# A change to a kernel

A Trainium2 kernel in raw Bass. Each change is traced through the code before it is run; then its result is given, and at the end why.

## The inputs

From the reference program:

~~~python
D_MODEL = 1024
BATCH = 1
SEQ = 1024
DEPTH = 1
DEC_BATCH = 8
DEC_SEQ = 1
PAST_LEN = 2048
PAGE_SIZE = 128
HEAD_DIM = 64
NSA_HEADS = 8
NSA_GROUPS = 2
HPG = NSA_HEADS // NSA_GROUPS
ROT_DIM = HEAD_DIM // 4
ROPE_THETA = 500000.0
CMP_BLK = 32
CMP_STRIDE = 16
CMP_HID = HEAD_DIM
SLC_BLK = 64
N_SEL = 16
WINDOW = 512
Q_BLK = 128
HG_HEADS = 4
HG_FDIM = 128
HG_IDIM = 128
HG_CHUNK = 64
D_FF = 2816
CONV_W = 3
EPS = 1e-6
NEG = -1e30
NSA_WIDTH = NSA_HEADS * HEAD_DIM
KV_WIDTH = NSA_GROUPS * HEAD_DIM
HG_FWIDTH = HG_HEADS * HG_FDIM
HG_IWIDTH = HG_HEADS * HG_IDIM
IN_SPLITS = (NSA_WIDTH, KV_WIDTH, KV_WIDTH, KV_WIDTH, KV_WIDTH, KV_WIDTH, KV_WIDTH, 3 * NSA_HEADS,
             HG_FWIDTH, HG_FWIDTH, HG_IWIDTH, HG_IWIDTH, D_MODEL, D_MODEL)
N_IN = sum(IN_SPLITS)
kernel_name = 'nsa_hgrn2_gated_hybrid_step'
~~~

The reference program's inputs, by name, type and shape:

~~~text
x_prompt: float32 [1, 1024, 1024]
x_sample: float32 [8, 1, 1024]
cache_cmp_k: float32 [1, 160, 128, 2, 64]
cache_cmp_v: float32 [1, 160, 128, 2, 64]
cache_slc_k: float32 [1, 160, 128, 2, 64]
cache_slc_v: float32 [1, 160, 128, 2, 64]
cache_win_k: float32 [1, 8, 512, 2, 64]
cache_win_v: float32 [1, 8, 512, 2, 64]
state_hgrn: float32 [1, 8, 4, 128, 128]
state_ffn_conv: float32 [1, 8, 2, 2816]
page_table: int32 [8, 16]
c_prompt: float32 [1, 1024]
c_sample: float32 [8, 1024]
ada_w: float32 [1, 1024, 6144]
ada_b: float32 [1, 6144]
norm_attn: float32 [1, 1024]
norm_ffn: float32 [1, 1024]
w_in: float32 [1, 1024, 5400]
q_gain: float32 [1, 64]
k_gain: float32 [1, 3, 64]
cmp_w1: float32 [1, 2, 2048, 64]
cmp_w2: float32 [1, 2, 64, 64]
cmp_pe: float32 [1, 2, 32, 64]
hg_lb: float32 [2, 512]
hg_norm: float32 [1, 128]
w_br_nsa: float32 [1, 512, 1024]
w_br_hg: float32 [1, 512, 1024]
w_out: float32 [1, 1024, 1024]
w_up: float32 [1, 1024, 5632]
conv_w: float32 [1, 3, 2816]
conv_b: float32 [1, 2816]
w_down: float32 [1, 2816, 1024]
~~~

## The kernel

This version passes the check below. Parts that the changes do not touch are left out, as marked.

~~~python
import math
import numpy as np
import concourse.bass as bass
import concourse.mybir as mybir
F32 = mybir.dt.float32
F32R = mybir.dt.float32r
BF16 = mybir.dt.bfloat16
I32 = mybir.dt.int32
U32 = mybir.dt.uint32
U8 = mybir.dt.uint8
ALU = mybir.AluOpType
ACT = mybir.ActivationFunctionType
AX = mybir.AxisListType
P = 128
D = 1024
KT = D // P
SEQ = 1024
NB = 8
TOK = SEQ + NB
TT = SEQ // P
CH = TOK // 3
HD = 64
NH = 8
NG = 2
HPG = NH // NG
# ... lines 26 to 36 left out
NS_S = PAST // SLC + 1
# ... lines 38 to 40 left out
FT = DFF // P
# ... lines 42 to 52 left out
        self.kind, self.t, self.h, self.lo, self.n, self.last = kind, t, h, lo, n, last
# ... lines 54 to 63 left out
        self.before = self.base + self.n
# ... lines 65 to 71 left out
    add = np.zeros((P, 2, P), np.float32)
# ... lines 73 to 107 left out
def allocate(nc):
# ... lines 109 to 126 left out
    s.identb = sb("identb", [P, P], BF16)
    s.ones = sb("ones", [P, P], F32)
    s.add = sb("add", [P, 2, P], BF16)
# ... lines 130 to 139 left out
    s.psall = nc.alloc_psum_tensor("psall", [P, 8 * 512], F32)
    s.ps = [s.psall[:, 512 * i:512 * (i + 1)] for i in range(8)]
    s.stage_sems = []
    def sem(name):
        s.stage_sems.append(nc.alloc_semaphore(name))
# ... lines 145 to 160 left out
def wait(eng, sem, value):
    if not isinstance(value, int) or value > 0:
        eng.wait_ge(sem, value)
# ... lines 164 to 176 left out
def bc(ap, shape):
    return ap.to_broadcast(list(shape))
# ... lines 179 to 186 left out
class Norm:
    def __init__(self, s, name, A, shift, t, lo, sq, logs, rstd, part, banks):
        self.s, self.A, self.shift, self.t, self.lo = s, A, shift, t, lo
        self.sq, self.logs, self.rstd, self.part, self.banks = sq, logs, rstd, part, banks
        self.squared, self.summed, self.rstd_ready = (s.sem(f"{name}_{x}") for x in ("squared", "summed", "rstd"))
        self.scaled, self.hi_ready, self.ready = (s.sem(f"{name}_{x}") for x in ("scaled", "hi", "ready"))
    def square(self, act, k):
        wait(act, self.summed, k - 1)
        act.activation(self.sq[k % 2], self.s.xT[:, k, :], ACT.Square).then_inc(self.squared, 1)
    def sum(self, pe, k):
        pe.wait_ge(self.squared, k + 1)
        for c in range(3):
            last = pe.matmul(self.s.ps[self.banks[c]][:, 0:CH], self.s.ones[:, :], self.sq[k % 2][:, c * CH:(c + 1) * CH],
                             start=(k == 0), stop=(k == KT - 1))
        last.then_inc(self.summed, 1)
    def root(self, act):
        s = self.s
        act.wait_ge(self.summed, KT)
        for c in range(3):
            last = act.activation(self.logs[:, c * CH:(c + 1) * CH], s.ps[self.banks[c]][:, 0:CH], ACT.Ln,
                                  bias=s.eps[:, 0:1], scale=1.0 / D)
        s.act_chain.link(act, last)
        act.activation(self.rstd, self.logs, ACT.Exp, scale=-0.5).then_inc(self.rstd_ready, 1)
        act.wait_ge(self.rstd_ready, 1)
    def take_high(self, act):
        s = self.s
        for k in range(KT):
            act.wait_ge(self.scaled, k + 1)
            act.activation(s.hT[:, k, 0:SEQ], self.t[:, k, 0:SEQ], ACT.Identity,
                           bias=s.mod[:, self.shift + k, 0:1]).then_inc(self.hi_ready, 1)
# ... lines 217 to 235 left out
def stage_modulation(nc, s, T, norm, projections):
# ... lines 237 to 251 left out
    with nc.Block() as block:
        @block.sync
        def _(sp):
# ... lines 255 to 257 left out
            for n in range(PANELS):
                wait(sp, panel_used, n - 3)
# ... lines 260 to 390 left out
class Splits:
    def __init__(self, s):
# ... lines 393 to 401 left out
        self.v_copied, self.v_high, self.v_low = (s.sem(f"v_{n}") for n in ("copied", "high", "low"))
# ... lines 403 to 405 left out
    def lower_keys(self, v, kind, turn):
        v.wait_ge(self.k_round, 2 * turn + 1)
        v.tensor_tensor(self.kx[kind][0:HD, :], self.raw[kind][HD:P, 0:SEQ], self.kx[kind][HD:P, :],
                        ALU.subtract).then_inc(self.k_low_x, 1)
        v.wait_ge(self.k_round, 2 * turn + 2)
        v.wait_ge(self.k_low_x, turn + 1)
        v.tensor_tensor(self.ka[kind][HD:P, :], self.raw[kind][0:HD, 0:SEQ], self.rounded[kind][0:HD, :],
                        ALU.subtract).then_inc(self.k_low_a, 1)
    def place_keys(self, act, kind, turn):
        act.wait_ge(self.k_low_a, turn + 1)
        act.activation(self.ka[kind][0:HD, :], self.rounded[kind][0:HD, :], ACT.Copy).then_inc(self.k_high, 1)
    def packed(self, part):
        heads = self.source[part].rearrange("p c k (g d) -> p (c k) g d", g=NG)
# ... lines 419 to 421 left out
    def high_values(self, act, part):
        act.wait_ge(self.v_copied, 1)
        wait(act, self.v_low, part)
        heads, packed = self.packed(part)
        act.activation(packed[:, :, :, 1, :], heads, ACT.Copy).then_inc(self.v_high, 1)
    def low_values(self, pool, part):
        pool.wait_ge(self.v_high, part + 1)
        heads, packed = self.packed(part)
        pool.tensor_tensor(packed[:, :, :, 0, :], heads, packed[:, :, :, 1, :], ALU.subtract).then_inc(self.v_low, 1)
class CompressInputs:
# ... lines 432 to 453 left out
    def index(self, v):
        ch = self.s.dve_chain
        v.wait_ge(self.paged, 32)
        ch.link(v, v.tensor_copy(self.pages_f, self.pages.bitcast(I32)))
        ch.link(v, v.tensor_scalar(self.pages_f, self.pages_f, float(SUB_PER_PAGE), self.sub[:, 0:1], ALU.mult, ALU.add))
        v.tensor_copy(self.s.gidx[:, :], self.pages_f).then_inc(self.idx_ready, 1)
def stage_token_major(nc, s, T, weights, norm, splits, inputs):
# ... lines 461 to 477 left out
    with nc.Block() as block:
# ... lines 479 to 492 left out
        def _(sp):
# ... lines 494 to 523 left out
            sp.wait_ge(splits.v_low, 2)
# ... lines 525 to 529 left out
            for b in range(3):
                sp.wait_ge(sent[b], 16 * sum((3 if u < 2 * NT else u % NT >= TT - WIN // P)
                                             for u in range(NT, 3 * NT) if u % 3 == b))
        @block.tensor
        def _(pe):
            def turn(u):
# ... lines 536 to 578 left out
        def _(act):
# ... lines 580 to 593 left out
            for u in range(UNITS):
# ... lines 595 to 638 left out
                act.activation(st[0:n, 16:24], st[0:n, 8:16], ACT.Exp, scale=-0.5).then_inc(rstd_ready, 1)
        @block.vector
        def _(v):
# ... lines 642 to 648 left out
            for u in range(3 * NT):
# ... lines 650 to 655 left out
                if g == 0:
                    kinds, heads, gain, out = NG, HPG, 0, qn[u % 3]
                elif g == 1:
                    kinds, heads, gain, out = 2, NG, 1, qn[u % 3]
                else:
                    kinds, heads, gain, out = 1, NG, 3, qn[u % 3]
# ... lines 662 to 667 left out
                v.tensor_reduce(sums, parts(sqt), AX.X, ALU.add).then_inc(summed, 1)
# ... lines 669 to 680 left out
                for kd in range(kinds):
                    row = s.gain[0:n, gain + (kd if g else 0), :].unsqueeze(1)
# ... lines 683 to 700 left out
def stage_compress(nc, s, T, splits, inputs):
# ... lines 702 to 716 left out
    def pipeline(eng, first, second, third):
        first(0, 0, NSUB_P)
        first(0, 1, NSUB_P)
        second(0, 0, NSUB_P)
        first(1, 0, NSUB_S)
        second(0, 1, NSUB_P)
        third(0, 0, NSUB_P)
        first(1, 1, NSUB_S)
        second(1, 0, NSUB_S)
        third(0, 1, NSUB_P)
        with eng.Fori(2, NB + 1) as q:
            first(q, 0, NSUB_S)
            second(q - 1, 1, NSUB_S)
            third(q - 1, 0, NSUB_S)
            first(q, 1, NSUB_S)
# ... lines 732 to 738 left out
    with nc.Block() as block:
# ... lines 740 to 744 left out
        def _(pool):
# ... lines 746 to 748 left out
            for b in range(NB):
                for a, src in enumerate((T["cache_cmp_k"], T["cache_cmp_v"])):
# ... lines 751 to 756 left out
        def _(pe):
# ... lines 758 to 769 left out
            def turn(q, a, n):
                pe.wait_ge(*((prompt_in[a], 16) if isinstance(q, int) and q == 0 else (rows_in[a], 16 * q)))
                for bank in range(4):
                    wait(pe, evac_a if bank % 2 else evac_v, 2 * (2 * q + a - 1) + bank // 2 + 1)
                    for j in range(4):
                        last = pe.transpose(s.ps[bank][:, j * P:j * P + n], rows[a][0:n, 4 * bank + j, :],
                                            s.ident[0:n, 0:n])
                    last.then_inc(turned, 1)
            def mix(q, a, n):
                pe.wait_ge(evac_a, 2 * (2 * q + a) + 2)
                pe.wait_ge(evac_v, 2 * (2 * q + a) + 2)
                wait(pe, summed, 2 * q + a - 1)
                out = view(s.ps[4 + a], 0, NG, P)[:, :, 0:n]
# ... lines 783 to 785 left out
            def make(q, a, n):
                m = n - 1
                pe.wait_ge(gelu, 2 * q + a + 1)
                wait(pe, placed, 2 * q + a - 1)
                for g in range(NG):
# ... lines 791 to 797 left out
            pipeline(pe, turn, mix, make)
        def evacuate(eng, copy, done, banks):
            def run(q, a, n):
                wait(eng, mixed, 2 * q + a - 1)
                for bank in banks:
                    eng.wait_ge(turned, 4 * (2 * q + a) + bank + 1)
                    src = view(s.ps[bank], 0, 2, 2, P)
                    for s2 in range(2):
                        for g in range(NG):
                            last = copy(pairs[a][s2 * HD:(s2 + 1) * HD, g, 2 * bank:2 * bank + 2, 0:n],
# ... lines 808 to 811 left out
        def _(act):
            act.wait_ge(pe_terms, 1)
            def lift_gelu(q, a, n):
                m = n - 1
                act.wait_ge(mixed, 2 * q + a + 1)
                wait(act, summed, 2 * q + a - 1)
                src = view(s.ps[4 + a], 0, NG, P)
                act.activation(lifted[a][0:HD, :, 0:m], src[HD:P, :, 1:n], ACT.Identity,
                               bias=pe_h[0:HD, a:a + 1]).then_inc(lift, 1)
                act.wait_ge(summed, 2 * q + a + 1)
                wait(act, made, 2 * q + a - 1)
# ... lines 823 to 827 left out
        def _(v):
# ... lines 829 to 834 left out
            def add(q, a, n):
                m = n - 1
                v.wait_ge(lift, 2 * q + a + 1)
                wait(v, gelu, 2 * q + a - 1)
                src = view(s.ps[4 + a], 0, NG, P)
                v.tensor_tensor(hid[a][0:HD, :, 0:m], src[0:HD, :, 0:m], lifted[a][0:HD, :, 0:m],
                                ALU.add).then_inc(summed, 1)
            def place(q, a, n):
                m = n - 1
                v.wait_ge(made, 2 * q + a + 1)
                if a == 0:
                    keys = s.kcT.rearrange("p q n -> p (q n)")
                    for g in range(NG):
                        half = slice(g * HD, (g + 1) * HD)
                        last = v.tensor_copy(keys[half, bass.ds(q * P, m)], s.ps[6][half, g * P:g * P + m])
                else:
                    values = s.vc.rearrange("p q n -> p (q n)")
                    last = v.tensor_copy(values[0:m, bass.ds(q * P, P)], s.ps[7][0:m, 0:P])
                last.then_inc(placed, 1)
            pipeline(v, evacuate(v, v.tensor_copy, evac_v, (0, 2)), add, place)
def stage_prompt_attention(nc, s, T, splits):
    PROB = 6656
    prob = view(s.ring, 0, PROB)
    cmp_prob = view(s.ring, PROB, NH, HD)
    kx, ka, values, v_low, k_high = splits.kx, splits.ka, splits.values, splits.v_low, splits.k_high
    split_T = [[s.work_short(1024 * i + 512 * part, 512) for part in range(2)] for i in range(3)]
    cmp_mul = view(s.work, 3072, TT, HD)
    o_low = view(s.work, 3584, 512)
    HALF = TT // 2
    q_split = [[s.work_short(6176 + 1024 * i + 512 * part, HPG, P) for part in range(2)] for i in range(2)]
    cmp_add = view(s.work, 23880, 256).bitcast(BF16).rearrange("p (t n) -> p t n", t=TT)
    cmp_add_f = view(s.ring, 0, TT, HD)
    vc_short = s.work_short(24136, NG, 2, HD)
    top = view(s.work, 24392, 4)
    total = view(s.work, 24396, 4, HPG)
# ... lines 870 to 876 stand in the diff
    vc_high, vc_split = s.sem("a_vc_high"), s.sem("a_vc_split")
    q_high_p, q_high_a, q_low_p, q_low_v = (s.sem(f"a_{n}") for n in ("q_high_p", "q_high_a", "q_low_p", "q_low_v"))
    scored, maxed, exped, inverted, normed = (s.sem(f"a_{n}") for n in ("scored", "maxed", "exped", "inverted", "normed"))
    cmp_masked, cmp_inverted, cmp_normed = s.sem("a_cmp_masked"), s.sem("a_cmp_inverted"), s.sem("a_cmp_normed")
    turned, high_done, low_done, pv = s.sem("a_turned"), s.sem("a_high"), s.sem("a_low"), s.sem("a_pv")
# ... lines 882 to 892 stand in the diff
                keys = ([None] if kind == 2 else []) + list(range(u.lo, t + 1))
                for c in keys:
                    tiles.append((u, c))
                u.last = len(tiles) - 1
                size = HPG * u.n * P
                at = 0 if at + size > PROB else at
                u.at, u.end = at, at + size
                at += size
                u.freed = max([w.last + 1 for w in units if w.at < u.end and u.at < w.end], default=0)
                u.items = ([("cmp", u, 0)] if kind == 2 and g == 0 else []) + [("head", u, j) for j in range(HPG)]
                items += u.items
                units.append(u)
    number = {(kind, u.index, j): i for i, (kind, u, j) in enumerate(items)}
    pair_items = [max(number[x[0], x[1].index, x[2]] for u in units if u.pair == p for x in u.items) for p in range(2 * TT)]
# ... lines 907 to 933 stand in the diff
            sp.dma_start(cmp_add_f, T["c_cmp_add"]).then_inc(masks_in, 16)
            sp.dma_start(cmp_mul, T["c_cmp_mul"]).then_inc(masks_in, 16)
# ... lines 936 to 942 stand in the diff
                pool.tensor_copy(buf[0][half], s.qT[half, :, cols]).then_inc(q_high_p, 1)
# ... lines 944 to 956 stand in the diff
                column = (u.g * HPG + j) * 3 + u.kind
                pool.wait_ge(inverted, heads_before[i] + 1)
                p = probability(u, j)
                pool.tensor_scalar(p, p, recip[:, u.index % 4, j:j + 1], s.gates[:, u.t, column:column + 1],
                                   ALU.mult, ALU.mult).then_inc(normed, 1)
            queries(0)
            queries(1)
            for new, old in ((T["s_wk"], T["cache_win_k"]), (T["s_wv"], T["cache_win_v"])):
# ... lines 965 to 980 stand in the diff
            pool.wait_ge(window_out, 32)
        @block.tensor
# ... lines 983 to 990 stand in the diff
                                  bc(cmp_add[:, u.t, :].unsqueeze(1), (P, HPG, HD)), start=True, stop=False)
                    for h in range(HPG):
                        for g in range(NG):
                            last = pe.matmul(ps[:, 512 * g + h * HD:512 * g + h * HD + NC_P],
                                             s.qT[g * HD:(g + 1) * HD, h, cols],
                                             s.kcT[g * HD:(g + 1) * HD, 0, 0:NC_P], start=False, stop=(h == HPG - 1))
                    last.then_inc(scored, 1)
                    return
                pe.wait_ge(q_low_p, u.pair + 1)
                pe.wait_ge(q_low_v, u.pair + 1)
# ... lines 1001 to 1017 stand in the diff
                u, c = tiles[i]
                if i == u.first:
# ... lines 1020 to 1026 stand in the diff
                else:
                    for j in range(HPG):
                        last = pe.transpose(turn_ps[i % 2][:, j * P:(j + 1) * P],
                                            probability(u, j)[:, (c - u.lo) * P:(c - u.lo + 1) * P], s.ident[:, :])
                last.then_inc(turned, 1)
            def weigh(i):
                u, c = tiles[i]
                pe.wait_ge(low_done, i + 1)
                if i == pair_first[u.pair]:
                    wait(pe, o_done, u.pair - 1)
                rows = NC_P if c is None else P
                if c is None:
                    pe.wait_ge(vc_split, 1)
                    kept = vc_short[0:NC_P, u.g].rearrange("p x d -> p (x d)")
                else:
                    pe.wait_ge(v_low, c // HALF + 1)
                    kept = values[c // HALF][:, c % HALF, u.kind - 1, u.g].rearrange("p x d -> p (x d)")
                for part in range(2):
                    last = pe.matmul(out_ps[u.pair % 2], kept, split_T[i % 3][part][0:rows],
                                     start=(i == pair_first[u.pair] and part == 0),
                                     stop=(i == pair_last[u.pair] and part == 1))
# ... lines 1048 to 1066 stand in the diff
                act.activation(buf[0][other], s.qT[half, :, cols], ACT.Copy).then_inc(q_high_a, 1)
            def exponent(i):
                kind, u, j = items[i]
                act.wait_ge(maxed, i + 1)
                if kind == "cmp":
                    flat = cmp_prob.rearrange("p h n -> p (h n)")
                    act.activation(flat, flat, ACT.Exp).then_inc(exped, 1)
                    return
# ... lines 1075 to 1082 stand in the diff
                rows = NC_P if c is None else P
                act.wait_ge(turned, i + 1)
                wait(act, pv, i - 2)
                act.activation(split_T[i % 3][0][0:rows], turn_ps[i % 2][0:rows, :], ACT.Copy).then_inc(high_done, 1)
            def lower_half(p):
                act.wait_ge(pv, pair_last[p] + 1)
                wait(act, o_done, p)
                act.activation(o_low[0:HD], out_ps[p % 2][HD:P, :], ACT.Copy).then_inc(o_half, 1)
            queries(0)
            queries(1)
            act.activation(vc_short[0:NC_P, :, 1, :], s.vc[0:NC_P, 0, :].rearrange("p (g d) -> p g d", g=NG),
# ... lines 1094 to 1116 stand in the diff
        @block.vector
# ... lines 1118 to 1124 stand in the diff
                    v.wait_ge(scored, pair_items[p - 2] + 1)
                v.tensor_tensor(buf[1][other], s.qT[half, :, cols], buf[0][half], ALU.subtract).then_inc(q_low_v, 1)
            def maximum(i):
                kind, u, j = items[i]
# ... lines 1129 to 1142 stand in the diff
                                bc(most.unsqueeze(3), (P, NG, HPG, HD)), ALU.subtract).then_inc(maxed, 1)
            def invert(i):
                kind, u, j = items[i]
                if kind == "head":
                    v.wait_ge(exped, i + 1)
                    if u.index >= 4:
# ... lines 1149 to 1156 stand in the diff
                ch.link(v, v.reciprocal(cmp_total, cmp_total))
                v.tensor_tensor(cmp_total, cmp_total, gate, ALU.mult).then_inc(cmp_inverted, 1)
            def low_part(i):
                u, c = tiles[i]
                rows = NC_P if c is None else P
                v.wait_ge(high_done, i + 1)
# ... lines 1163 to 1169 stand in the diff
            queries(0)
            queries(1)
            v.wait_ge(masks_in, 32)
            v.tensor_copy(cmp_add, cmp_add_f).then_inc(mask_cast, 1)
# ... lines 1174 to 1198 stand in the diff
def stage_decode_attention(nc, s, T, next_weights):
    ROWS = NB * NH
    BUFS = 4
    buf = [view(s.ring, 2048 * i, 16, P) for i in range(BUFS)]
    of = [(b + 2) % BUFS for b in range(NB)]
    win_keys = [view(s.ring, 512 * b, 4, P) for b in range(NB)]
    win_vals = [view(s.work, 12384 + 512 * b, 4, P) for b in range(NB)]
    SLOTS = 3
    keys_hi = [s.work_short(8256 + 1024 * i, 512) for i in range(SLOTS)]
    keys_lo = [s.work_short(8768 + 1024 * i, 512) for i in range(SLOTS)]
    q_hi, q_lo = s.work_short(11328, NB * 72), s.work_short(24536, NB * 72)
    q_own = view(s.work, 25112, NB * 72)
    rows = view(s.work, X3, 2048)[0:ROWS]
# ... lines 1212 to 1221 left out
    grp = view(s.work, Y + 448, NB * NG)
# ... lines 1223 to 1235 left out
    o_rows = view(s.work, X3, NB, P)[0:NH]
    O = s.psall[0:NH, 0:2 * 512].rearrange("p (b c) -> p b c", c=P)
# ... lines 1238 to 1242 left out
    def source(i):
        return (win_keys[i], 0, s.ps[5]) if i < NB else (buf[of[i // 4 - 2]], 4 * (i % 4), s.ps[i % 4])
    def batch(i):
        return i if i < NB else i // 4 - 2
    with nc.Block() as block:
# ... lines 1248 to 1265 left out
        def _(pool):
            def gather(src, b):
                pool.indirect_dma_start(
                    out=buf[of[b]].rearrange("p t c -> p (t c)"), out_offset=None,
                    in_=src[0].rearrange("n (j t) g d -> (n j) (t g d)", t=CMP_STRIDE),
                    in_offset=bass.IndirectOffsetOnAxis(ap=s.gidx[:, b:b + 1], axis=0)).then_inc(buf_in[of[b]], 16)
            for b in range(NB):
                if b >= 2:
                    pool.wait_ge(turned, 4 * (b - 1))
                gather(T["cache_slc_k"], b)
            for b in range(NB):
# ... lines 1277 to 1280 left out
                gather(T["cache_slc_v"], b)
        @block.tensor
        def _(pe):
# ... lines 1284 to 1290 left out
            def turn(i):
                b = batch(i)
                src, first, _ = source(i)
# ... lines 1294 to 1297 left out
                wait(pe, lo_done, i - 1)
                for k in range(4):
                    last = pe.transpose(s.ps[6 + i % 2][:, k * P:(k + 1) * P], src[:, first + k, :], s.ident[:, :])
                last.then_inc(turned, 1)
            def score(i):
                b = batch(i)
                out = source(i)[2][0:ROWS, :]
                mine = slice(b * ROWS, (b + 1) * ROWS)
                pe.wait_ge(lo_done, i + 1)
                pe.matmul(out, q_hi[:, mine], keys_hi[i % SLOTS], start=(b == 0), stop=False)
                pe.matmul(out, q_hi[:, mine], keys_lo[i % SLOTS], start=False, stop=False)
                pe.matmul(out, q_lo[:, mine], keys_hi[i % SLOTS], start=False, stop=(b == NB - 1)).then_inc(scored, 1)
# ... lines 1310 to 1324 left out
            def to_keys(n, banks, small_at):
                for k in range(n):
                    last = pe.transpose(banks[k // 8][:, (k % 8) * ROWS:(k % 8 + 1) * ROWS],
# ... lines 1328 to 1335 left out
            for i in range(STEPS):
                turn(i)
                if i >= 2:
                    score(i - 2)
# ... lines 1340 to 1345 left out
            score(STEPS - 2)
            score(STEPS - 1)
            head = lambda w, b: w[:, b * NH:(b + 1) * NH]
# ... lines 1349 to 1351 left out
            for b in range(NB):
                pe.matmul(O[:, b, :], head(cmp_pT[0:NC_S], b), s.vc[0:NC_S, 1 + b, :], start=(b % 4 == 0), stop=False,
# ... lines 1354 to 1378 left out
        def _(act):
# ... lines 1380 to 1388 left out
            for i in range(STEPS):
                act.wait_ge(turned, i + 1)
                wait(act, scored, i - SLOTS + 1)
# ... lines 1392 to 1398 left out
        def _(v):
# ... lines 1400 to 1437 left out
            mine, other = bc(imp.unsqueeze(2), (ROWS, NS_S, NS_S)), bc(imp.unsqueeze(1), (ROWS, NS_S, NS_S))
# ... lines 1439 to 1452 left out
            def softmax_start(n, kind):
                new = st[:, 2 + kind:3 + kind]
# ... lines 1455 to 1458 left out
            def softmax_end(n, kind):
                new = st[:, 2 + kind:3 + kind]
# ... lines 1461 to 1480 left out
            after = {1: compressed_rows, 4: compressed_scale, 7: compressed_weights, 11: importance, 12: window_start,
# ... lines 1482 to 1537 left out
def stage_hgrn(nc, s, T, first_weights, next_weights):
# ... lines 1539 to 1543 left out
    X = [view(s.work, 21360, SEQ), view(s.work, 22384, SEQ), view(s.ring, 4096, SEQ)]
# ... lines 1545 to 1562 left out
    diff, exped, x_ready, dec_exped = s.sem("g_diff"), s.sem("g_exped"), s.sem("g_x_ready"), s.sem("g_dec_exped")
    level, picked = s.sem("g_level"), s.sem("g_picked")
# ... lines 1565 to 1583 left out
    with nc.Block() as block:
# ... lines 1585 to 1600 left out
        def _(pool):
            def load_states(h):
                wait(pool, states_out, 32 * h)
                wait(pool, dec_out, h)
# ... lines 1605 to 1609 left out
            def centre(h, u):
                bp = b[h % 2][:, 0:SEQ]
                pool.wait_ge(scanned, h + 1)
                if u in (0, 1, 2):
                    wait(pool, level, OUTS * (h - 1) + 5 + u)
# ... lines 1615 to 1629 left out
                else:
                    pool.wait_ge(oh_done, h + 1)
                    pairs = bp.rearrange("p (b m) -> p b m", m=2)
                    pool.tensor_tensor(X[2][:, 0:SEQ // 2], pairs[:, :, 1], pairs[:, :, 0], ALU.subtract).then_inc(diff, 1)
# ... lines 1634 to 1641 left out
            for n in range(LAST):
# ... lines 1643 to 1654 left out
                elif u == 3:
                    centre(h, 4)
                    pool.wait_ge(dec_in, 32 * (h + 1))
                    pool.tensor_tensor(vb, vb, bc(k[h % 2][:, SEQ:TOK].unsqueeze(2), (P, NB, P)), ALU.mult).then_inc(vb_ready, 1)
                elif u == 4:
                    centre(h, 5)
                    pool.wait_ge(dec_exped, h + 1)
                    pool.tensor_tensor(state, state, bc(dec_d.unsqueeze(2), (P, NB, P)), ALU.mult).then_inc(state_scaled, 1)
# ... lines 1663 to 1677 left out
        def _(pe):
            def project(n):
# ... lines 1680 to 1686 left out
                wait(pe, evac, n - 1)
# ... lines 1688 to 1692 left out
            def decay_level(h, u):
                o = OUTS * h + u
                pe.wait_ge(x_ready, LEVELS * h + u + 1)
                wait(pe, picked, o - 2)
# ... lines 1697 to 1705 left out
            def diagonal(h):
                for half in range(2):
                    o = OUTS * h + LEVELS + half
                    pe.wait_ge(picked, o - 2)
# ... lines 1710 to 1714 left out
            def attend(h, u):
                p = h % 2
                if u <= 6:
                    if u == 3:
                        pe.wait_ge(kd_ready, h + 1)
                        wait(pe, o_read, h)
# ... lines 1721 to 1733 left out
                if u == 7:
# ... lines 1735 to 1740 left out
                    pe.wait_ge(picked, OUTS * (h + 1))
# ... lines 1742 to 1765 left out
        def _(act):
            ch = s.act_chain
            def exponent(h, u):
                x = X[(0, 1, 2, 1, 0, 1, 2)[u]]
                act.wait_ge(diff, 8 * h + (0, 1, 2, 4, 5, 6, 7)[u] + 1)
                if u == 6:
                    act.activation(x[:, 0:SEQ // 2], x[:, 0:SEQ // 2], ACT.Exp).then_inc(exped, 1)
                    return
                m = 64 >> u
                act.activation(early(x, m), early(x, m), ACT.Exp, scale=-1.0)
                act.activation(late(x, m), late(x, m), ACT.Exp).then_inc(exped, 1)
            def evacuate(n):
# ... lines 1778 to 1780 left out
                if kind == 0:
                    if c == 0 and r >= 2:
                        act.wait_ge(diff, 8 * (r - 1))
                    act.activation(b[p][:, cols], src, ACT.Exp, scale=-1.0).then_inc(evac, 1)
# ... lines 1785 to 1789 left out
                else:
                    if c == 0 and r >= 1:
                        wait(act, o_read, r - 1)
                        wait(act, dec_done, r - 1)
# ... lines 1794 to 1796 left out
                    act.activation(k[1 - p][:, cols], src, ACT.Exp, scale=-1.0).then_inc(evac, 1)
                if c == 2 and kind != 1:
# ... lines 1799 to 1801 left out
                    act.activation(x, x, ACT.Exp, scale=-1.0).then_inc(done, 1)
            def attend(h, u):
                p = h % 2
                if u == 0:
                    act.wait_ge(scanned, h + 1)
                    wait(act, state_scaled, h)
                    act.activation(dec_d, b[p][:, SEQ:TOK], ACT.Exp).then_inc(dec_exped, 1)
                if u <= 2:
                    exponent(h, u)
                if u == 2:
                    act.wait_ge(diff, 8 * h + 4)
                    act.activation(X[0], X[0], ACT.Exp, scale=-1.0).then_inc(exped, 1)
                    exponent(h, 3)
                if u == 3:
                    act.wait_ge(level, OUTS * h + 3)
                    act.activation(X[2], b[p][:, 0:SEQ], ACT.Exp).then_inc(exped, 1)
# ... lines 1818 to 1822 left out
                if u == 8:
                    act.wait_ge(dec_sum, h + 1)
                    ch.link(act, act.activation(lnd, s.ps[5][:, NB:2 * NB], ACT.Ln, bias=s.eps[:, 0:1], scale=1.0 / P))
                    act.activation(rstd_d, lnd, ACT.Exp, scale=-0.5).then_inc(rstd_d_ready, 1)
            def square_output(h):
                act.wait_ge(o_ready, h + 1)
                wait(act, o_scaled, h)
# ... lines 1830 to 1834 left out
                act.activation(rstd, lnv, ACT.Exp, scale=-0.5).then_inc(rstd_ready, 1)
            act.preload_act_table_set(SAFE)
            act.wait_ge(lb_sub, 1)
            act.activation(st[:, 8:16], st[:, 8:16], ACT.Exp).then_inc(lb_exp, 1)
# ... lines 1839 to 1850 left out
        def _(v):
# ... lines 1852 to 1854 left out
            pair = st[:, 8:16].rearrange("p (a r) -> p a r", a=2)
# ... lines 1856 to 1861 left out
            v.tensor_tensor(pair, rows, bc(most.unsqueeze(1), (P, 2, 4)), ALU.subtract).then_inc(lb_sub, 1)
# ... lines 1863 to 1889 left out
            def pick(h, u):
                o = OUTS * h + u
                v.wait_ge(level, o + 1)
                wait(v, picked, o)
                m = 64 >> u
                dst = AT.rearrange("p c (b h m) -> p c b h m", h=2, m=m)[:, :, :, 1, :]
                mask = masks[:, u, :].rearrange("p (b m) -> p b m", m=m).unsqueeze(1)
                src = s.ps[2 + o % 3].rearrange("p (c b m) -> p c b m", c=TT, m=m)
                v.copy_predicated(dst, bc(mask, (P, TT, 64 // m, m)), src).then_inc(picked, 1)
            def pick_diagonal(h):
                for half in range(2):
                    o = OUTS * h + LEVELS + half
                    v.wait_ge(level, o + 1)
                    v.wait_ge(picked, OUTS * h + LEVELS)
                    mask = masks[:, 7:9, :].rearrange("p a n -> p (a n)").unsqueeze(1)
                    v.copy_predicated(AT[:, 4 * half:4 * half + 4, :], bc(mask, (P, 4, P)),
                                      view(s.ps[2 + o % 3], 0, 4, P)).then_inc(picked, 1)
            def weigh(h, u):
                p = h % 2
                x = X[(0, 1, 2, 1, 0, 1, 2)[u]]
                v.wait_ge(exped, 9 * h + (0, 1, 2, 4, 6, 7, 8)[u] + 1)
                if u == 6:
                    half = x[:, 0:SEQ // 2]
                    v.tensor_tensor(half, half, late(q[p][:, 0:SEQ], 1)[:, :, 0], ALU.mult).then_inc(x_ready, 1)
                    return
                m = 64 >> u
                v.tensor_tensor(early(x, m), early(x, m), early(k[p][:, 0:SEQ], m), ALU.mult)
                v.tensor_tensor(late(x, m), late(x, m), late(q[p][:, 0:SEQ], m), ALU.mult).then_inc(x_ready, 1)
            def attend(h, u):
# ... lines 1919 to 1923 left out
                if u == 3:
                    v.wait_ge(exped, 9 * h + 4)
                    v.tensor_tensor(X[0], X[0], k[p][:, 0:SEQ], ALU.mult).then_inc(kd_ready, 1)
# ... lines 1927 to 1932 left out
                if u == 4:
                    v.wait_ge(exped, 9 * h + 6)
                    v.tensor_copy(dec, chunks(X[2])[:, :, P - 1])
                    v.tensor_tensor(s.oH[:, h, 0:SEQ], q[p][:, 0:SEQ], X[2], ALU.mult).then_inc(oh_done, 1)
                if u == 6:
                    v.wait_ge(updates, h + 1)
                    wait(v, states_out, 32 * h)
# ... lines 1940 to 2123 left out
def stage_out_projection(nc, s, T, norm):
# ... lines 2125 to 2134 left out
    with nc.Block() as block:
# ... lines 2136 to 2153 left out
        def _(pe):
            for n in range(KT):
# ... lines 2156 to 2168 left out
                for c in range(3 if n else 0):
                    cols = slice(c * CH, (c + 1) * CH)
                    wait(pe, added, 3 * n + c - BANKS + 1)
# ... lines 2172 to 2229 left out
def stage_ffn(nc, s, T, up_weights, norm):
# ... lines 2231 to 2263 left out
    with nc.Block() as block:
# ... lines 2265 to 2365 left out
        def _(act):
# ... lines 2367 to 2370 left out
            def body(g, par, up, down):
                for h in range(2 if up else 0):
# ... lines 2373 to 2384 left out
                    tap, bias = conv[:, bass.ds(2 * FT + f, 1)], conv[:, bass.ds(3 * FT + f, 1)]
                    act.wait_ge(v_read, 3 * f + 1)
                    act.activation(y[:, 0:SEQ], u[:, 2:SEQ + 2], ACT.Identity, scale=tap, bias=bias)
                    act.activation(y[:, SEQ:TOK], tails[:, bass.ds(10 * f + 2, NB)], ACT.Identity, scale=tap,
                                   bias=bias).then_inc(conv_a, 1)
# ... lines 2390 to 2482 left out
def stage_output(nc, s, T):
# ... lines 2484 to 2486 left out
    with nc.Block() as block:
        @block.tensor
        def _(pe):
            for t in range(TT + 1):
                n = rows_of(t)
                for half in range(2):
                    g = 2 * t + half
                    wait(pe, done[half], t - 3)
# ... lines 2495 to 2498 left out
        def copy_half(eng, copy, half):
            for t in range(TT + 1):
                n = rows_of(t)
                eng.wait_ge(turned, 2 * t + half + 1)
                wait(eng, sent[t % 2], 16 * (t // 2))
# ... lines 2504 to 2574 left out
~~~

## The check

Each version is built for the chip and then run in the instruction-level simulator with its race detector on. The run must end, and the outputs must be finite and agree with the reference within bounds. A version can fail by a data race, a semaphore race, a deadlock, NaN or inf, wrong values, a read of memory that it has not written, or a refusal by the build. The simulator fills memory that was never written with NaN and refuses most reads of bytes that still belong to an earlier tile. The race detector takes semaphore waits and drains, with what follows from them, as order. Queue order serves between TensorE's matmuls and transposes, except in the row-tile case below; on another engine it does not order a compute instruction's write after an earlier compute instruction's read, whatever the distance. It also counts as data races, when nothing orders them, two engines on one PSUM bank and 32-partition quadrant, reads included; two matmuls from different row tiles of one tiling mode into one bank and quadrant; and two Pool instructions in which different Q7 cores both read or both write the same 16 partitions, the cores being counted from each operand's start partition. A wait on an engine's compute instruction covers its earlier compute instructions. Most reads of SBUF or PSUM bytes last written under another tensor's name are refused, padding included.

## Change 1, to the kernel above

~~~diff
--- before.py
+++ after.py
@@ -870,7 +870,6 @@
     recip = view(s.work, 24412, 4, HPG)
     cmp_top = view(s.work, 24428, NH)
     cmp_total = view(s.work, 24436, NH)
-    score = [s.psall[:, 1024 * i:1024 * (i + 1)] for i in range(2)]
     turn_ps = [s.ps[4], s.ps[5]]
     out_ps = [s.ps[6], s.ps[7]]
     masks_in, mask_cast, window_out = s.sem("a_masks"), s.sem("a_mask_cast"), s.sem("a_window_out")
@@ -882,11 +881,11 @@
     o_half, o_done, o_moved = s.sem("a_o_half"), s.sem("a_o_done"), [s.sem(f"a_o_moved_{e}") for e in "pav"]
     units, tiles, items = [], [], []
     at = 0
-    for t in range(TT):
+    for turn_t, t in enumerate(reversed(range(TT))):
         for g in range(NG):
             for kind in (1, 2):
                 u = Core()
-                u.t, u.g, u.kind, u.pair = t, g, kind, 2 * t + g
+                u.t, u.g, u.kind, u.pair, u.row = t, g, kind, 2 * turn_t + g, turn_t
                 u.lo = 0 if kind == 1 else max(0, t - WIN // P)
                 u.n = t + 1 - u.lo
                 u.index, u.first = len(units), len(tiles)
@@ -907,27 +906,44 @@
     pair_first = [min(u.first for u in units if u.pair == p) for p in range(2 * TT)]
     pair_last = [max(u.last for u in units if u.pair == p) for p in range(2 * TT)]
     heads_before = [sum(k == "head" for k, _, _ in items[:i]) for i in range(len(items) + 1)]
-    plan = []
-    AHEAD = 7
-    nxt, q_next = 0, 2
-    for i, (u, c) in enumerate(tiles):
-        if q_next < 2 * TT and pair_items[q_next - 2] < nxt:
-            plan.append(("queries", q_next))
-            q_next += 1
-        for k in range(2 * HPG):
-            if nxt == len(items):
-                break
-            new = items[nxt][1]
-            if not (new.index <= u.index or (k < 2 and new.first <= i + AHEAD and new.freed <= i)):
-                break
-            assert new.pair < q_next
-            plan.append(("score", nxt))
-            nxt += 1
-        plan.append(("tile", i))
-    def place(u):
-        return 512 - P * ((u.n + 1) // 2) if u.n > 4 else 0
+    SCORE_BANKS = 4
+    banks, freed_by = [], []
+    bank = 0
+    for i, (kind, u, j) in enumerate(items):
+        size = 1 if kind == "head" and u.n <= 4 else 2
+        bank = 0 if bank + size > SCORE_BANKS else bank
+        freed_by.append(max((w + 1 for w, (b, z) in enumerate(banks) if b < bank + size and bank < b + z), default=0))
+        banks.append((bank, size))
+        bank = (bank + size) % SCORE_BANKS
+    LOOK, SPACE, LEAST, SPARE = 4.0, 1.0, 0.5, 2.0
+    begins = []
+    for i, (kind, u, j) in enumerate(items):
+        later = len(u.items) - 1 - u.items.index(items[i])
+        p = max(u.first - LOOK - later * SPACE, begins[-1] + LEAST if begins else -LOOK * HPG, u.freed - SPARE)
+        begins.append(max(min(p, u.first - 0.1 + 0.0001 * i), u.freed - 0.9))
+    def of_items(name, after, before=None, picked=("cmp", "head")):
+        steps = []
+        for i, (kind, u, j) in enumerate(items):
+            if kind in picked:
+                p = begins[i] + after
+                steps.append((p if before is None else min(p, u.first + before + 0.0001 * i), name, i))
+        return steps
+    def of_tiles(name, after):
+        return [(i + after, name, i) for i in range(len(tiles))]
+    def of_pairs(name, after):
+        return [(pair_last[p] + after, name, p) for p in range(2 * TT)]
+    def of_queries(after):
+        return [(begins[pair_items[p - 2]] + after, "queries", p) for p in range(2, 2 * TT)]
+    def in_order(*steps):
+        return [(name, i) for _, name, i in sorted(sum(steps, []))]
+    def scores_of(i):
+        b, z = banks[i]
+        return s.psall[:, 512 * b:512 * (b + z)]
     def probability(u, j):
         return prob[:, u.at + j * u.n * P:u.at + (j + 1) * u.n * P]
+    def token_cols(p):
+        t = TT - 1 - p // 2
+        return slice(t * P, (t + 1) * P)
     with nc.Block() as block:
         @block.sync
         def _(sp):
@@ -936,7 +952,7 @@
         @block.gpsimd
         def _(pool):
             def queries(p):
-                g, cols, buf = p % 2, slice(p // 2 * P, (p // 2 + 1) * P), q_split[p % 2]
+                g, cols, buf = p % 2, token_cols(p), q_split[p % 2]
                 half = slice(g * HD, (g + 1) * HD)
                 if p >= 2:
                     pool.wait_ge(scored, pair_items[p - 2] + 1)
@@ -944,13 +960,15 @@
                 pool.wait_ge(q_high_p, p + 1)
                 pool.tensor_tensor(buf[1][half], s.qT[half, :, cols], buf[0][half], ALU.subtract).then_inc(q_low_p, 1)
                 pool.wait_ge(q_low_p, p + 1)
+            def mask(i):
+                u = items[i][1]
+                pool.wait_ge(exped, i + 1)
+                pool.tensor_tensor(cmp_prob, cmp_prob, bc(cmp_mul[:, u.t, :].unsqueeze(1), (P, NH, HD)),
+                                   ALU.mult).then_inc(cmp_masked, 1)
             def normalise(i):
                 kind, u, j = items[i]
                 if kind == "cmp":
-                    pool.wait_ge(exped, i + 1)
-                    pool.tensor_tensor(cmp_prob, cmp_prob, bc(cmp_mul[:, u.t, :].unsqueeze(1), (P, NH, HD)),
-                                       ALU.mult).then_inc(cmp_masked, 1)
-                    pool.wait_ge(cmp_inverted, u.t + 1)
+                    pool.wait_ge(cmp_inverted, u.row + 1)
                     pool.tensor_tensor(cmp_prob, cmp_prob, bc(cmp_total.unsqueeze(2), (P, NH, HD)),
                                        ALU.mult).then_inc(cmp_normed, 1)
                     return
@@ -965,16 +983,19 @@
                 pool.dma_start(new[0, :, 0:WIN - 1].rearrange("b t g d -> b (t g d)"),
                                old[0, :, 1:WIN].rearrange("b t g d -> b (t g d)")).then_inc(window_out, 16)
             heads = cmps = 0
-            for what, i in plan:
-                if what == "queries":
-                    pool.wait_ge(v_low, 2)
+            pool.wait_ge(v_low, 2)
+            for what, i in in_order(of_items("mask", 1.7, picked=("cmp",)), of_items("normalise", 1.6, picked=("head",)),
+                                    of_items("normalise", 2.8, picked=("cmp",)), of_queries(2.9)):
+                if what == "mask":
+                    mask(i)
+                elif what == "normalise":
+                    normalise(i)
+                    heads += items[i][0] == "head"
+                    cmps += items[i][0] == "cmp"
+                else:
                     wait(pool, normed, heads)
                     wait(pool, cmp_normed, cmps)
                     queries(i)
-                elif what == "score":
-                    normalise(i)
-                    heads += items[i][0] == "head"
-                    cmps += items[i][0] == "cmp"
             pool.wait_ge(o_done, 2 * TT)
             pool.tensor_copy(s.oN[:, 3, 0:SEQ], s.qT[:, 3, 0:SEQ]).then_inc(o_moved[0], 1)
             pool.wait_ge(o_moved[0], 1)
@@ -983,8 +1004,8 @@
         def _(pe):
             def scores(i):
                 kind, u, j = items[i]
-                wait(pe, exped, i - 1)
-                ps, cols = score[i % 2], slice(u.t * P, (u.t + 1) * P)
+                wait(pe, exped, freed_by[i])
+                ps, cols = scores_of(i), slice(u.t * P, (u.t + 1) * P)
                 if kind == "cmp":
                     for g in range(NG):
                         pe.matmul(ps[:, 512 * g:512 * g + 256], s.identb[:, :],
@@ -1001,17 +1022,16 @@
                 pe.wait_ge(q_high_a, u.pair + 1)
                 keys = (kx if u.g else ka)[u.kind - 1]
                 q_hi, q_lo = (part[:, j, :] for part in q_split[u.pair % 2])
-                begin = place(u)
-                for c0, c1 in ((0, u.n),) if u.n <= 4 else ((0, (u.n + 1) // 2), ((u.n + 1) // 2, u.n)):
+                for c0, c1 in ((0, u.n),) if u.n <= 4 else ((0, 4), (4, u.n)):
                     diag, far = c1 == u.n, u.kind == 2 and u.t >= WIN // P and c0 == 0
-                    out = ps[:, begin + c0 * P:begin + c1 * P]
+                    out = ps[:, c0 * P:c1 * P]
                     moving = keys[:, (u.lo + c0) * P:(u.lo + c1) * P]
                     pe.matmul(out, q_hi, moving, start=True, stop=False)
                     last = pe.matmul(out, q_lo, moving, start=False, stop=not (diag or far))
                     if far:
-                        last = pe.matmul(ps[:, begin:begin + P], s.identb[:, :], s.add[:, 1, :], start=False, stop=not diag)
+                        last = pe.matmul(ps[:, 0:P], s.identb[:, :], s.add[:, 1, :], start=False, stop=not diag)
                     if diag:
-                        last = pe.matmul(ps[:, begin + (u.n - 1) * P:begin + u.n * P], s.identb[:, :], s.add[:, 0, :],
+                        last = pe.matmul(ps[:, (u.n - 1) * P:u.n * P], s.identb[:, :], s.add[:, 0, :],
                                          start=False, stop=True)
                 last.then_inc(scored, 1)
             def turn(i):
@@ -1020,7 +1040,7 @@
                     pe.wait_ge(normed, HPG * (u.index + 1))
                 wait(pe, low_done, i - 1)
                 if c is None:
-                    pe.wait_ge(cmp_normed, u.t + 1)
+                    pe.wait_ge(cmp_normed, u.row + 1)
                     for j in range(HPG):
                         last = pe.transpose(turn_ps[i % 2][0:NC_P, j * P:(j + 1) * P],
                                             cmp_prob[:, u.g * HPG + j, 0:NC_P], s.ident[:, :])
@@ -1048,19 +1068,17 @@
                 last.then_inc(pv, 1)
             pe.wait_ge(mask_cast, 1)
             pe.wait_ge(k_high, 2)
-            for what, i in plan:
-                if what == "score":
+            for what, i in in_order(of_items("scores", 0.5, -0.05), of_tiles("turn", 0.0), of_tiles("weigh", 2.4)):
+                if what == "scores":
                     scores(i)
-                elif what == "tile":
+                elif what == "turn":
                     turn(i)
-                    if i >= 2:
-                        weigh(i - 2)
-            weigh(len(tiles) - 2)
-            weigh(len(tiles) - 1)
+                else:
+                    weigh(i)
         @block.scalar
         def _(act):
             def queries(p):
-                g, cols, buf = p % 2, slice(p // 2 * P, (p // 2 + 1) * P), q_split[p % 2]
+                g, cols, buf = p % 2, token_cols(p), q_split[p % 2]
                 half, other = slice(g * HD, (g + 1) * HD), slice((1 - g) * HD, (2 - g) * HD)
                 if p >= 2:
                     act.wait_ge(scored, pair_items[p - 2] + 1)
@@ -1075,8 +1093,7 @@
                 wait(act, turned, u.freed)
                 if u.index >= 4:
                     act.wait_ge(inverted, HPG * (u.index - 4) + j + 1)
-                begin = place(u)
-                act.activation(probability(u, j), score[i % 2][:, begin:begin + u.n * P], ACT.Exp, bias=top[:, i % 4:i % 4 + 1],
+                act.activation(probability(u, j), scores_of(i)[:, 0:u.n * P], ACT.Exp, bias=top[:, i % 4:i % 4 + 1],
                                accum_out=total[:, u.index % 4, j:j + 1]).then_inc(exped, 1)
             def high_part(i):
                 u, c = tiles[i]
@@ -1094,23 +1111,16 @@
                            ACT.Copy).then_inc(vc_high, 1)
             act.wait_ge(mask_cast, 1)
             act.wait_ge(v_low, 2)
-            waiting = []
-            for what, i in plan:
-                if what == "queries":
+            for what, i in in_order(of_items("exponent", 1.8, 0.45), of_tiles("high_part", 0.5), of_pairs("lower_half", 3.6),
+                                    of_queries(2.9)):
+                if what == "exponent":
+                    exponent(i)
+                elif what == "high_part":
+                    high_part(i)
+                elif what == "lower_half":
+                    lower_half(i)
+                else:
                     queries(i)
-                elif what == "score":
-                    if len(waiting) == 2:
-                        exponent(waiting.pop(0))
-                    waiting.append(i)
-                elif what == "tile":
-                    while waiting and items[waiting[0]][1].index <= tiles[i][0].index:
-                        exponent(waiting.pop(0))
-                    high_part(i)
-                    while waiting:
-                        exponent(waiting.pop(0))
-                    if i >= 2 and i - 2 in pair_last:
-                        lower_half(pair_last.index(i - 2))
-            lower_half(2 * TT - 1)
             act.wait_ge(o_done, 2 * TT)
             act.activation(s.oN[:, 2, 0:SEQ], s.qT[:, 2, 0:SEQ], ACT.Copy).then_inc(o_moved[1], 1)
             act.wait_ge(o_moved[1], 1)
@@ -1118,7 +1128,7 @@
         def _(v):
             ch = s.dve_chain
             def queries(p):
-                g, cols, buf = p % 2, slice(p // 2 * P, (p // 2 + 1) * P), q_split[p % 2]
+                g, cols, buf = p % 2, token_cols(p), q_split[p % 2]
                 half, other = slice(g * HD, (g + 1) * HD), slice((1 - g) * HD, (2 - g) * HD)
                 v.wait_ge(q_high_p, p + 1)
                 if p >= 2:
@@ -1129,14 +1139,13 @@
                 v.wait_ge(scored, i + 1)
                 wait(v, exped, i - 3)
                 if kind == "head":
-                    begin = place(u)
-                    v.tensor_reduce(top[:, i % 4:i % 4 + 1], score[i % 2][:, begin:begin + u.n * P], AX.X, ALU.max,
+                    v.tensor_reduce(top[:, i % 4:i % 4 + 1], scores_of(i)[:, 0:u.n * P], AX.X, ALU.max,
                                     negate=True).then_inc(maxed, 1)
                     return
-                if u.t:
+                if u.row:
                     old = units[u.index - 2]
                     v.wait_ge(turned, old.first + 1)
-                heads = score[i % 2].rearrange("p (g j n) -> p g j n", g=NG, n=HD)[:, :, 0:HPG]
+                heads = scores_of(i).rearrange("p (g j n) -> p g j n", g=NG, n=HD)[:, :, 0:HPG]
                 most = cmp_top.rearrange("p (g j) -> p g j", g=NG)
                 ch.link(v, v.tensor_reduce(most, heads, AX.X, ALU.max))
                 v.tensor_tensor(cmp_prob.rearrange("p (g j) n -> p g j n", g=NG), heads,
@@ -1149,8 +1158,8 @@
                         v.wait_ge(normed, HPG * (u.index - 4) + j + 1)
                     v.reciprocal(recip[:, u.index % 4, j:j + 1], total[:, u.index % 4, j:j + 1]).then_inc(inverted, 1)
                     return
-                v.wait_ge(cmp_masked, u.t + 1)
-                wait(v, cmp_normed, u.t)
+                v.wait_ge(cmp_masked, u.row + 1)
+                wait(v, cmp_normed, u.row)
                 gate = s.gates[:, u.t, :].rearrange("p (h c) -> p h c", c=3)[:, :, 0]
                 ch.link(v, v.tensor_reduce(cmp_total, cmp_prob, AX.X, ALU.add))
                 ch.link(v, v.tensor_scalar(cmp_total, cmp_total, 1e-30, None, ALU.max))
@@ -1163,7 +1172,7 @@
                 hi, lo = (x[0:rows] for x in split_T[i % 3])
                 v.tensor_tensor(lo, turn_ps[i % 2][0:rows, :], hi, ALU.subtract).then_inc(low_done, 1)
             def gather(p):
-                g, cols = p % 2, slice(p // 2 * P, (p // 2 + 1) * P)
+                g, cols = p % 2, token_cols(p)
                 v.wait_ge(o_half, p + 1)
                 v.tensor_tensor(s.qT[g * HD:(g + 1) * HD, :, cols], view(out_ps[p % 2], 0, HPG, P)[0:HD],
                                 o_low[0:HD].rearrange("p (j n) -> p j n", j=HPG), ALU.add).then_inc(o_done, 1)
@@ -1174,25 +1183,19 @@
             v.wait_ge(vc_high, 1)
             v.tensor_tensor(vc_short[0:NC_P, :, 0, :], s.vc[0:NC_P, 0, :].rearrange("p (g d) -> p g d", g=NG),
                             vc_short[0:NC_P, :, 1, :], ALU.subtract).then_inc(vc_split, 1)
-            waiting = []
-            for what, i in plan:
-                if what == "queries":
+            for what, i in in_order(of_items("maximum", 0.8, 0.54), of_items("invert", 2.0, 0.56, picked=("head",)),
+                                    of_items("invert", 3.1, 0.56, picked=("cmp",)), of_tiles("low_part", 0.6),
+                                    of_pairs("gather", 4.2), of_queries(2.92)):
+                if what == "maximum":
+                    maximum(i)
+                elif what == "invert":
+                    invert(i)
+                elif what == "low_part":
+                    low_part(i)
+                elif what == "gather":
+                    gather(i)
+                else:
                     queries(i)
-                elif what == "score":
-                    maximum(i)
-                    waiting.append(i)
-                elif what == "tile":
-                    mine = [w for w in waiting if items[w][1].index <= tiles[i][0].index]
-                    waiting = [w for w in waiting if w not in mine]
-                    for w in mine:
-                        invert(w)
-                    low_part(i)
-                    for w in waiting:
-                        invert(w)
-                    waiting = []
-                    if i >= 2 and i - 2 in pair_last:
-                        gather(pair_last.index(i - 2))
-            gather(2 * TT - 1)
             v.wait_ge(o_done, 2 * TT)
             v.tensor_copy(s.oN[:, 0:2, 0:SEQ], s.qT[:, 0:2, 0:SEQ]).then_inc(o_moved[2], 1)
             v.wait_ge(o_moved[2], 1)
~~~

### Trace

1. The hunks in order.
 - `score` (two 1024-column PSUM views) is dropped.
 - Tiles run from t=7 down to t=0, with `u.row = turn_t` and `u.pair = 2 * turn_t + g`.
 - `plan`, `AHEAD` and `place` give way to `banks`/`freed_by` over PSUM banks 0-3, to `begins`, and to sorted virtual times (`of_items`, `of_tiles`, `of_pairs`, `of_queries`, `in_order`). `token_cols` is new.
 - Pool: `queries` columns change, `mask` is split from `normalise`, and the dispatch loop is new.
 - PE: `scores` waits `exped, freed_by[i]` and writes `scores_of(i)` from column 0; dispatch is new.
 - Scalar: `exponent` reads `scores_of(i)`; dispatch is new.
 - Vector: `maximum`, `invert` and `gather` are re-indexed; dispatch is new.

2. Units. `PROB` is 6656, `WIN // P` is 4, and a unit takes 512·n columns. Kind 1 has n=t+1 and t+1 tiles. Kind 2 has n=min(t+1,5), with one extra tile for `None`. Tiles per t are 28, 26, 24, 22, 18, 14, 10, 6, so t=2 begins at tile 118. Items per t are 17: 4 heads, a cmp and 4 heads for g=0, then 8 heads for g=1. At t=2 the items start at 85.

3. Score banks. Is one item ever placed over its immediate predecessor, so that PE waits on an exponent too near? For t≥4 all 68 items have size 2 and alternate banks 0-1 and 2-3. From t=3 heads have size 1 and the cmp falls on an even bank after four heads: at t=3 it takes 0-1, at t=2 it takes 2-3. Each overlap reaches back at least two items. `wait(pe, exped, freed_by[i])` covers the last overlapping item, and the exponent follows the maximum through `maxed`, so both readers are finished. The PSUM reuse closes. The added matmul splits `((0, 4), (4, u.n))` stay inside one 512-column bank each.

4. Semaphore numbering needs each list to keep item order. `begins` rises by `LEAST` or is capped at `u.first - 0.1 + 0.0001 * i`, which rises with i; its floor `u.freed - 0.9` stays below that cap since freed ≤ first. The per-engine caps (-0.05, 0.45, 0.54, 0.56) keep that order. So `exped`, `scored`, `inverted` and `normed` are counted in item order.

5. PE against the exponent. `scores(j)` stands at `begins[j] + 0.5` or just under `u.first`. With j two past w, that is at least begins[w]+1.5 unless a cap binds. A `high_part(k)` queued before `exponent(w)` has k < begins[w]+1.3, so its `turn(k)` precedes `scores(j)` on PE; under the cap, k is at most first-1. No cycle here. `weigh` at i+2.4, `lower_half` at +3.6 and `gather` at +4.2 also go forward.

6. Pool against vector is the remaining pair. Pool's lists: head `normalise` at +1.6, `mask` at +1.7, cmp `normalise` at +2.8, `of_queries(2.9)`. Vector's: head `invert` at `min(begins + 2.0, first + 0.56)`, `of_queries(2.92)`. The waits are `pool.wait_ge(inverted, heads_before[i] + 1)` in `normalise`, and `v.wait_ge(q_high_p, p + 1)` at the head of vector's `queries`. Question: with L the last item of pair p-2, can a later item i have normalise before Pool's queries, yet invert after vector's queries? That needs begins[i] between begins[L]+0.92 and begins[L]+1.3, with the invert cap not binding.

7. First trips. Unit 0 (first 0, freed 0): begins -0.9, -0.4, then the caps near -0.1. Unit 1 (first 8): cmp 0.4003, then 1, 2, 3, 4, so L=8 has 4. Unit 2 (first 14, freed 8): 7.1. The difference is 3.1, which is clear. Pair 1: L=16 has 18 and the next is 21.1, also clear.

8. Middle trip, t=3. Unit 17 (first 104, freed 100): cmp at the floor 99.1, then 99.6, 100.1, 100.6, 101.1. L=76 has 101.1. Unit 18 (first 109, freed 100): item 77 is max(109-4-3, 101.6)=102, a difference of 0.9. Pool's `normalise(77)` at 103.6 precedes queries(10) at 104.0; vector's `invert(77)` at 104.0 precedes queries(10) at 104.02. This one passes by 0.02.

9. t=2.
 - Unit 19 takes columns 0..2048, unit 20 takes 2048..3584, unit 21 takes 3584..5120 and unit 22 takes 5120..6656.
 - Freed values: unit 20 overlaps unit 17 (last 108), giving 109; units 21 and 22 overlap unit 18 (last 112), giving 113.
 - Firsts: unit 20 is 118, unit 21 is 121 (four tiles), unit 22 is 125.
 - Unit 20, items 85-88: 111, 112, 113, 114.
 - Unit 21: cmp 89 is max(113, 114.5)=114.5; 90 is 115; 91 is 115.5; 92 is 116; 93 is max(117, 116.5, 111)=117. The cap near 120.9 and floor 112.1 do not bind. L for pair 10 is 93, with begins 117.
 - Unit 22, item 94 has later=3: max(125-4-3=118, 117.5, 111)=118, with cap near 124.9 and floor 112.1. begins[94] is 118, a difference of exactly 1.0, inside the window of step 6.

10. Queue order there, for queries(12).
 - Pool: `normalise(94)` at 119.6, then `queries(12)` at 119.9.
 - Vector: `queries(12)` at 119.92, then `invert(94)` at min(120.0, 125.57)=120.0.
 - Vector blocks on `q_high_p` ≥ 13. Pool's `queries` raises that semaphore once per p, so the thirteenth increment is `queries(12)`, behind `normalise(94)`. That one waits for `inverted` to count item 94, raised only by vector's `invert(94)`, behind the blocked wait.
 - Item 94 is a head, so it counts in `heads_before`, and `invert` is the only printed producer. The gaps 0.3 and 0.08 exceed any rounding. The Trainium skill's hang page names an unsatisfiable set of semaphore waits as a cause of a hang; this is one.

11. Other places, briefly. `cmp_prob` reuse: `old = units[u.index - 2]` at unit 4r+1 is the kind-2 g=1 unit of the previous row, which is the last reader, so `turned` still orders it. `token_cols(p)` maps pair p to t=7-p//2, matching `u.t`, while `cmp_inverted`, `cmp_masked` and `cmp_normed` use `u.row`, matching the new counting. The new operands keep the same engines and memories: Pool touches only SBUF.

12. Weighing. The cycle of step 10 follows from static queue order, so it holds on every schedule. No earlier race appears in the printed lines: bank reuse, probability columns and `top` slots each have a wait. The forecast is that the run stops in the prompt attention stage, at queries for pair 12, with Pool and vector waiting on each other.

Verdict before the run: it deadlocks (chance of passing: 4 in 100).

### Result

The version deadlocked.

~~~text
DeadlockException: Deadlock detected!
simulate(): machine quiescent with 14 timeline(s) still parked — deadlock:
  Core 0: DVE waits for PL, PL waits for DVE.
  The program has branches, so an instruction said to be still to come may never run.
  Core 0: DVE is stuck at I-8344 (EventSemaphore, just before kernel.py:1136): a_q_high_p (Sem174) is 12 and must be >= 13. PL I-3760 (TensorCopy, kernel.py:959) would add 1, but comes 2 instructions after I-3756, where PL is stuck; 3 more instructions would add to it.
  Core 0: PL is stuck at I-3756 (TensorScalarPtr, kernel.py:978): a_inverted (Sem181) is 88 and must be >= 89. DVE I-8348 (Reciprocal, kernel.py:1159) would add 1, but comes 3 instructions after I-8344, where DVE is stuck; 39 more instructions would add to it.
  Core 0: ACT is stuck at I-7184 (EventSemaphore, just before kernel.py:1096): a_maxed (Sem179) is 96 and must be >= 97. DVE I-8353 (TensorReduce, kernel.py:1142) would add 1, but comes 6 instructions after I-8344, where DVE is stuck; 39 more ins
~~~

## Trying a fix

Step 10 found this: PL at line 978 has 88 of 89 a_inverted, DVE before line 1136 has 12 of 13 a_q_high_p, and each missing increment stands behind the other's wait. Pool's queries must precede every normalise whose invert follows vector's queries; 2.4 gives 0.8 against 0.92.

~~~diff
--- before.py
+++ after.py
@@ -986,5 +986,5 @@
             pool.wait_ge(v_low, 2)
             for what, i in in_order(of_items("mask", 1.7, picked=("cmp",)), of_items("normalise", 1.6, picked=("head",)),
-                                    of_items("normalise", 2.8, picked=("cmp",)), of_queries(2.9)):
+                                    of_items("normalise", 2.8, picked=("cmp",)), of_queries(2.4)):
                 if what == "mask":
                     mask(i)
~~~

A normalise now precedes Pool's queries only below a gap of 0.8, where its invert precedes vector's queries. This also covers items 112 and 120, each 1.0 past its L. Pool's queries needs scored of L, at 0.5, and its waits on its own earlier work stay. Begins recounted to item 135 show no further cycle; a race hidden behind the stop remains the risk. Chance of passing: 87 in 100.

The patched version passed the check.

The pass confirms that Pool and vector no longer block each other at pair 12, nor at any later pair; the patched version was not run on a chip. Besides items 112 and 120, item 102 had the same fault: it begins at 125, 1.0 past item 101 at 124, the last of pair 11. The patch cures the fault by moving one constant, and adds no wait. It gives up some of Pool's lead: a head's `normalise` 0.8 to 1.3 past the last item of pair p-2 now follows `queries`. Raising vector's `of_queries(2.92)` above 3.3 would mend the same pair of orders.

## Why change 1 failed

The deciding rule is the code's: an engine meets its waits in queue order, so a producer placed behind a blocked wait does not run until that wait is met; where each of two engines' missing increments stands behind the other's wait, neither is ever met. In the starting kernel one shared `plan` had vector run all outstanding inverts before the next queries. A chip would hang too (not run): the Trainium skill's hang page lists unsatisfiable semaphore waits as a cause.

The trace in hindsight. The forecast of a deadlock was right. Steps 6, 9 and 10 decided it: the window of 0.92 to 1.3, the gap of 118 - 117 = 1.0, and the two queue orders. Step 8's margin of 0.02 also holds.

The first result settles that the `queries` steps of pairs up to 11 run and that the stop falls at the `queries` of pair 12; item 94, which is stuck, belongs to pair 11, so that pair does not finish. It does not test the claims of steps 3 and 11 beyond that point; the patched version's pass does so in the simulator. The trace named no second fault, and the pass shows none.

To carry over. When a shared issue plan is replaced by separately sorted queues per engine, compare the two engines' orders for every pair of steps that wait on each other, over every gap between items that the lists hold and not only those of the first trips: two orders can agree for small and for large gaps and differ in a window between.
